# A change to a kernel

A Trainium2 kernel in raw Bass. Each change is traced through the code before it is run; then its result is given, and at the end why.

## The inputs

From the reference program:

~~~python
D_MODEL = 1024
BATCH = 1
SEQ = 256
DEPTH = 1
DEC_BATCH = 1
DEC_SEQ = 1024
PAST_LEN = 256
GRID_W = 64
EPS = 1e-6
D_HY = 512
HY_SHORT = 3
N_BANDS = 8
FILT_EMB = 1 + 2 * N_BANDS
FILT_HID = 64
DECAY_SLOW = -math.log(1e-2) / 1.5
DECAY_FAST = -math.log(1e-2) / 0.3
D_FN = 512
N_FN_GROUPS = 4
FN_GROUP = D_FN // N_FN_GROUPS
D_RG = 1024
N_RG_BLOCKS = 8
RG_BLOCK = D_RG // N_RG_BLOCKS
RG_CONV = 4
RG_C = 8.0
D_FF = -(-8 * D_MODEL // (3 * 256)) * 256
D_IN = 3 * D_HY + D_FN + 2 * D_RG + 3 * D_MODEL
SPLITS = (3 * D_HY, 3 * D_HY + D_FN, 3 * D_HY + D_FN + D_RG, 3 * D_HY + D_FN + 2 * D_RG)
kernel_name = 'hybrid_hyena_fnet_rglru_prefix_step'
_drawn_inputs = setup_inputs
def setup_inputs(seed: int = 0) -> dict:
    key = jax.random.key(seed)
    ks = iter(jax.random.split(key, 48))
    def nrm(shape, scale):
        return jax.random.normal(next(ks), shape, jnp.float32) * scale
    D = D_MODEL
    lam_u = jax.random.uniform(next(ks), (DEPTH, 2, D_RG), jnp.float32, 0.9, 0.999)
    return {
        'x_prompt': nrm((BATCH, SEQ, D), 1.0),
        'x_sample': nrm((DEC_BATCH, DEC_SEQ, D), 1.0),
        'c': nrm((DEC_BATCH, D), 1.0),
        'state_rglru': nrm((DEC_BATCH, DEPTH, 2, D_RG), 0.5),
        'c_ctx': nrm((D,), 1.0),
        'norm1_g': 1.0 + nrm((DEPTH, D), 0.02),
        'norm2_g': 1.0 + nrm((DEPTH, D), 0.02),
        'w_ada': nrm((DEPTH, D, 6 * D), 0.5 * D ** -0.5),
        'b_ada': nrm((DEPTH, 6 * D), 0.01),
        'w_in': nrm((DEPTH, D, D_IN), D ** -0.5),
        'hy_conv_w': nrm((DEPTH, HY_SHORT, 3 * D_HY), HY_SHORT ** -0.5),
        'hy_conv_b': nrm((DEPTH, 3 * D_HY), 0.01),
        'hy_f_w1': nrm((DEPTH, FILT_EMB, FILT_HID), FILT_EMB ** -0.5),
        'hy_f_b1': nrm((DEPTH, FILT_HID), 0.1),
        'hy_f_w2': nrm((DEPTH, FILT_HID, FILT_HID), FILT_HID ** -0.5),
        'hy_f_b2': nrm((DEPTH, FILT_HID), 0.1),
        'hy_f_w3': nrm((DEPTH, FILT_HID, 4 * D_HY), FILT_HID ** -0.5),
        'hy_f_freq': 1.0 + nrm((DEPTH, FILT_HID), 0.1),
        'hy_bias': nrm((DEPTH, 2, D_HY), 0.1),
        'w_a': nrm((DEPTH, D_HY, D), D_HY ** -0.5),
        'w_b': nrm((DEPTH, D_FN, D), D_FN ** -0.5),
        'rg_conv_w': nrm((DEPTH, RG_CONV, D_RG), RG_CONV ** -0.5),
        'rg_conv_b': nrm((DEPTH, D_RG), 0.01),
        'rg_wr': nrm((DEPTH, 2, N_RG_BLOCKS, RG_BLOCK, RG_BLOCK), RG_BLOCK ** -0.5),
        'rg_br': nrm((DEPTH, 2, D_RG), 0.01),
        'rg_wi': nrm((DEPTH, 2, N_RG_BLOCKS, RG_BLOCK, RG_BLOCK), RG_BLOCK ** -0.5),
        'rg_bi': nrm((DEPTH, 2, D_RG), 0.01),
        'rg_lam': jnp.log(lam_u) - jnp.log1p(-lam_u),
        'w_c': nrm((DEPTH, D_RG, D), D_RG ** -0.5),
        'w_o': nrm((DEPTH, D, D), D ** -0.5),
        'w_gu': nrm((DEPTH, D, 2 * D_FF), D ** -0.5),
        'w_down': nrm((DEPTH, D_FF, D), D_FF ** -0.5),
        'final_g': 1.0 + nrm((D,), 0.02),
    }
def setup_inputs(seed=0):
    import zlib
    import numpy as np
    out = dict(_drawn_inputs(seed))
    spreads = {}
    factors = {'state_rglru': 8.0,
     'norm1_g': 3.687,
     'norm2_g': 8.0,
     'rg_br': 29.325,
     'rg_bi': 26.166,
     'final_g': 7.554,
     'rg_conv_b': 6.258}
    for name, (base, spread) in spreads.items():
        noise = np.random.default_rng([zlib.crc32(name.encode()), seed]).standard_normal(out[name].shape)
        drawn = base * np.exp(spread * noise) if base else spread * noise
        out[name] = __import__('jax').numpy.asarray(drawn.astype(out[name].dtype))
    for name, factor in factors.items():
        out[name] = (out[name] * factor).astype(out[name].dtype)
    return out
~~~

## The kernel

This version passes the check below. Parts that the changes do not touch are left out, as marked.

~~~python
import math
from contextlib import ExitStack
import numpy as np
import concourse.bass as bass
from concourse import mybir
F32 = mybir.dt.float32
F32R = mybir.dt.float32r
ALU = mybir.AluOpType
ACT = mybir.ActivationFunctionType
AX_X = mybir.AxisListType.X
P = 128
D = 1024
# ... lines 13 to 16 left out
NT = NL + NC
# ... lines 18 to 29 left out
ADA_FIRST = 8
ROWS_FIRST = ADA_FIRST // 2
# ... lines 32 to 46 left out
R_CONV, R_CONVB, R_BR, R_BI, R_ST = 512, 516, 517, 519, 521
R_ALL = 523
TILES_L1, TILES_L2, TILES_L3 = 16, 16, 24
TILES_A, TILES_C, TILES_O = 4, 8, 8
L2_TILE0 = TILES_L1
L3_TILE0 = L2_TILE0 + TILES_L2
# ... lines 53 to 237 left out
def build_program(nc, dr):
    ctx = ExitStack()
    with ctx:
        def sem(name):
            return ctx.enter_context(nc.semaphore(name))
        def sb(stack, name, shape, dt=F32):
            return stack.enter_context(nc.sbuf_tensor(name, shape, dt))
# ... lines 245 to 247 left out
        st = ExitStack()
# ... lines 249 to 264 left out
        k_bias = sb(ctx, "k_bias", [P, 32])
        sp_w = sb(ctx, "sp_w", [P, 6, 2 * KD])
        sp_pos = sb(ctx, "sp_pos", [P, 2 * KD])
        sp_neg = sb(ctx, "sp_neg", [P, 2 * KD])
        cvec = sb(ctx, "cvec", [P, KD, 2])
        csilu = sb(ctx, "csilu", [P, KD, QUAD])
        banks = ctx.enter_context(nc.psum_tensor("ps", [P, 8 * 512], F32))
        ps = [banks[:, 512 * b:512 * b + 512] for b in range(8)]
        fwd_stack = ExitStack()
        fwd = sb(fwd_stack, "fwd", [P, FH, 3, P])
        filt_ada = sb(fwd_stack, "filt_ada", [P, T])
        h2f = filt_ada[:, 0:HALF_T]
        ada_row = sb(fwd_stack, "ada_row", [P, 512])
        ada_w = [sb(fwd_stack, f"ada_w{s}", [P, KD * 256]) for s in range(2)]
        ident = sb(fwd_stack, "ident", [P, P])
        ada_w += ada_early
        st = ExitStack()
        x_in = sb(st, "x_in", [P, KD, T])
        x_sq_sum = sb(st, "x_sq_sum", [P, T])
        x_sq = [sb(st, f"x_sq{s}", [P, T]) for s in range(2)]
        rstd_ctx = x_sq[1][:, LAT:T]
        f_bias = sb(st, "f_bias", [P, 2])
        u_t = [sb(st, f"u_t{s}", [P, 512]) for s in range(2)]
        rstd_col = sb(st, "rstd_col", [P, 2 * NT])
        rstd_diag = sb(st, "rstd_diag", [P, NT, P])
        f_vec = sb(st, "f_vec", [P, 3])
        f_w1 = sb(st, "f_w1", [FILT_EMB, FILT_HID])
        f_w2 = sb(st, "f_w2", [P, FILT_HID])
        ada_rows = [ada_row] + [sb(st, f"ada_row{r}", [P, 512]) for r in range(1, ROWS_FIRST)]
        st.close()
        st = ExitStack()
        hout = [sb(st, f"hout{s}", [P, T]) for s in range(2)]
        decay = sb(st, "decay", [P, NT, P])
        w3 = sb(st, "w3", [P, 2 * P])
        taps = sb(st, "taps", [P, NT, 2, P])
        tsum = sb(st, "tsum", [P, NT, P])
        kstage = sb(st, "kstage", [P, 2 * FH, P])
        f_a = sb(st, "f_a", [P, 20, P])
        f_t = sb(st, "f_t", [P, 12, P])
        ss_k = sb(st, "ss_k", [P, 2, P])
        taps_sq_b = kstage[:, 0:2 * NT, :]
        st.close()
        st = ExitStack()
        r_b, i_b, a_b = ([sb(st, f"{name}0", [P, T])] for name in ("r_b", "i_b", "a_b"))
# ... lines 309 to 319 stand in the diff
        fn_ch = sb(st, "fn_ch", [P, 4, P])
        fn_t = sb(st, "fn_t", [P, NT, 2, P])
        fn_u = sb(st, "fn_u", [P, NT, P])
        fn_a = sb(st, "fn_a", [P, 20, P])
        fn_c = sb(st, "fn_c", [P, NT, 2, P])
        st.close()
        fn_y = fn_u[:, :, :].rearrange("p n c -> p (n c)")
        fn_tmp = fn_c[:, :, :, :].rearrange("p n d c -> p (n d) c")
        st = ExitStack()
        fwd3 = sb(st, "fwd3", [P, FH, 3, P])
        ident3 = sb(st, "ident3", [P, P])
        inv = sb(st, "inv", [P, FH, 3, P])
        v_b = sb(st, "v_b", [P, T])
        x_b = sb(st, "x_b", [P, T])
        hy_y = sb(st, "hy_y", [P, 20, P])
        g_st = sb(st, "g_st", [P, T])
        z_b = sb(st, "z_b", [P, T])
        sb(st, "under_ztok", [P, 8])
        ztok = sb(st, "ztok", [P, FH, P])
        hy_a = sb(st, "hy_a", [P, 2 * FH, P])
        hy_z = sb(st, "hy_z", [P, 2 * FH, P])
        hy_k = sb(st, "hy_k", [P, 2 * FH, P])
        st.close()
        low_stack = ExitStack()
        z2_hi = sb(low_stack, "z2_hi", [P, 4, T], F32R)
        z2_lo = sb(low_stack, "z2_lo", [P, 4, T], F32R)
        x1 = sb(low_stack, "x1", [P, KD, T])
        st = ExitStack()
        wo_first = [sb(st, "wo_first0", [P, D], F32R)]
        sb(st, "under_side", [P, 136])
        side = [sb(st, f"side{s}", [P, T]) for s in range(2)]
        sb(st, "under_hy_k", [P, 512])
        zraw = [sb(st, f"zraw{s}", [P, T]) for s in range(2)]
        early = ExitStack()
        sb(early, "under_zraw3", [P, 512])
        zraw3 = sb(early, "zraw3", [P, T])
        early.close()
        early = ExitStack()
        wo_first.append(sb(early, "wo_first1", [P, D], F32R))
        early.close()
        sq_end = [sb(st, f"sq_end{s}", [P, 512]) for s in range(2)]
        ident_end = sb(st, "ident_end", [P, P])
        rstd_end = sb(st, "rstd_end", [P, 2 * NT])
# ... lines 363 to 367 left out
        st = ExitStack()
# ... lines 369 to 372 left out
        st = ExitStack()
# ... lines 374 to 391 left out
        rpack_in = [sem(f"rpack_in{s}") for s in range(2)]
        fn_const_in, fn_in, hy_const_in = sem("fn_const_in"), sem("fn_in"), sem("hy_const_in")
# ... lines 394 to 397 left out
        k_stored, zc_stored = sem("k_stored"), sem("zc_stored")
# ... lines 399 to 407 left out
        act_step, dve_step = sem("act_step"), sem("dve_step")
# ... lines 409 to 414 left out
        mod_ready = sem("mod_ready")
        sp_ready = sem("sp_ready")
# ... lines 417 to 429 left out
        xr_ready, xr_used = sem("xr_ready"), sem("xr_used")
        a2_ready = sem("a2_ready")
        m2_ready, root_ready = sem("m2_ready"), sem("root_ready")
        zc_ready, scanned = sem("zc_ready"), sem("scanned")
# ... lines 434 to 453 left out
        ROW_UNIT = tuple(range(5, 5 + ROWS_FIRST))
        TURN_UNIT = 5 + ROWS_FIRST
        u_setup = MixUnits([0] * MIX_BANKS, 6 + ROWS_FIRST)
# ... lines 457 to 491 left out
        def _(sp):
            def load_tile(t, slot):
                sp.dma_start(w_raw[slot][:], stream[t]).then_inc(raw_in[slot], 16)
            def load_ahead(t, slot):
                sp.wait_ge(split_done, t + 1)
                load_tile(t + 2, slot)
            sp.dma_start(feats[:], dr["feats"]).then_inc(filt1_in, 16)
            sp.dma_start(f_w1[:], dr["f_w1"]).then_inc(filt1_in, 16)
            sp.dma_start(f_vec[:], dr["f_vec"]).then_inc(filt_in, 16)
            sp.dma_start(f_w2[:], dr["f_w2"]).then_inc(filt_in, 16)
            sp.dma_start(vec[:], dr["vec"]).then_inc(vec_in, 16)
            sp.dma_start(x_in[:, 0, :], dr["x"][0]).then_inc(x_loaded[0], 16)
            sp.dma_start(cvec[:], dr["cvec"]).then_inc(cvec_in, 16)
            for k in range(1, KD):
                sp.dma_start(x_in[:, k, :], dr["x"][k]).then_inc(x_loaded[k], 16)
            sp.dma_start(ident[:], dr["ident"]).then_inc(ident_in, 16)
            for g in range(ADA_FIRST):
                sp.dma_start(ada_w[g][:], dr["w_ada"][g]).then_inc(ada_in[g], 16)
            load_tile(0, 0)
            load_tile(1, 1)
            sp.dma_start(fwd[:], dr["fwd"]).then_inc(consts_in, 16)
            sp.wait_ge(ada_row_ready, 1)
            for g in range(2):
                sp.dma_start(ada_w[g][:], dr["w_ada"][ADA_FIRST + g]).then_inc(ada_in[g], 16)
            for stored in (k_stored, za_stored, zb_stored, zc_stored, gate_stored, hy_stored[0], hy_stored[1]):
                sp.sem_inc(stored, 16)
            sp.sem_inc(zc_stored, 16)
            sp.wait_ge(h_ready, 3 * KD)
            def load_taps(i):
                sp.dma_start(w3[:], dr["w3"][i]).then_inc(w3_in, 16)
                sp.dma_start(decay[:], dr["decay"][i]).then_inc(decay_in, 16)
            def l1_pass(i, last):
                load_ahead(2 * i + 1, 1)
                if not last:
                    sp.wait_ge(taps_ready, i + 1)
                    load_taps(i + 1)
                sp.wait_ge(hy_conved, 2 * i + 3)
                sp.dma_start(dr["hy_s"][2 * i + 1], hout[1][:]).then_inc(hy_stored[1], 16)
                if not last:
                    load_ahead(2 * i + 2, 0)
                    sp.wait_ge(ada_row_ready, i + (ROWS_FIRST + 1))
                    for g in range(2):
                        sp.dma_start(ada_w[g][:], dr["w_ada"][2 * i + (ADA_FIRST + 2 + g)]).then_inc(ada_in[g], 16)
                    sp.wait_ge(hy_conved, 2 * i + 4)
                    sp.dma_start(dr["hy_s"][2 * i + 2], hout[0][:]).then_inc(hy_stored[0], 16)
# ... lines 537 to 553 stand in the diff
                load_ahead(2 * n + (L2_TILE0 + 1), 1)
                if s:
                    sp.wait_ge(mix_free[u2.bank(FN2_UNIT + 2)], u2.nth(m, FN2_UNIT + 2) + 1)
                    sp.dma_start(dr["zb_s"][m], fn_y).then_inc(zb_stored, 16)
                    sp.wait_ge(zb_stored, 16 * m + 32)
                    if n < KD - 1:
                        sp.dma_start(fn_u[:], dr["hy_s"][m + 13]).then_inc(fn_in, 16)
                    else:
                        sp.dma_start(ident3[:], dr["ident"]).then_inc(hy_const_in, 16)
                        sp.dma_start(fwd3[:], dr["fwd"]).then_inc(hy_const_in, 16)
                        sp.dma_start(inv[:], dr["inv"]).then_inc(hy_const_in, 16)
                        sp.dma_start(v_b[:], dr["hy_s"][0]).then_inc(v_in, 16)
                if n:
                    sp.wait_ge(zc_ready, n + 1)
                if n < KD - 1:
                    sp.dma_start(rpack[1 - s][:], dr["rpack"][n + 1]).then_inc(rpack_in[1 - s], 16)
                if n:
                    sp.wait_ge(zc_stored, 16 * n + 16)
                    sp.dma_start(dr["zc_s"][n - 1], g_ry[1 - s][:]).then_inc(zc_stored, 16)
# ... lines 573 to 578 stand in the diff
                buf, loaded, _, splits = raw_z(n)
                if splits:
                    sp.wait_ge(z_split, splits)
                sp.dma_start(buf[:], src).then_inc(loaded, 16)
            def load_side(n, src):
                if 2 <= n < 10:
                    for b in range(3):
                        sp.wait_ge(*branch_free(n - 2, b))
                elif n >= 10:
                    sp.wait_ge(side_used, n - 9)
                sp.dma_start(side[n % 2][:], src).then_inc(side_in[n % 2], 16)
            z_src = [dr["zb_s"][c] for c in range(4)] + [dr["zc_s"][n] for n in range(8)] + \
                    [dr["za_s"][c] for c in range(4)]
            gate_src = [dr["gate_s"][8 + m] for m in range(8)] + [dr["gate_s"][16 + m] for m in range(8)] + \
                       [dr["gate_s"][m] for m in range(8)]
            def store_gate(c, j):
                for b in range(3):
                    sp.wait_ge(proj_free[b], 6 * c + (L3_TILE0 + j + 2))
                sp.dma_start(dr["gate_s"][6 * c + j], g_st[:]).then_inc(gate_stored, 16)
            def l3_pass(c, first, last):
                t = 6 * c + L3_TILE0
                for order in range(2):
                    load_ahead(t + 3 * order, 3 * order % 2)
                    store_gate(c, 3 * order)
                    if first and order == 0:
                        sp.wait_ge(zc_ready, KD + 1)
                        sp.wait_ge(zc_stored, 16 * KD + 16)
                        sp.dma_start(dr["zc_s"][KD - 1], g_ry[1][:]).then_inc(zc_stored, 16)
                        sp.dma_start(dr["state_out"], fin[:]).then_inc(fin_stored, 16)
                        sp.wait_ge(zc_stored, 16 * (2 + KD))
                    sp.wait_ge(z_ready, 2 * c + (order + 1))
                    sp.dma_start(x_b[:], dr["hy_s"][c + (4 + 4 * order)]).then_inc(xg_in, 16)
                    sp.dma_start(hy_k[:], dr["k_s"][c + 4 * order]).then_inc(k_in, 16)
                    if order == 1 and not last:
                        sp.dma_start(v_b[:], dr["hy_s"][c + 1]).then_inc(v_in, 16)
                    if order == 1 and last:
                        load_z(2, dr["zb_s"][2])
                        load_z(3, dr["zb_s"][3])
                    for g in range(3):
                        j = 3 * order + g
                        if g:
                            load_ahead(t + j, j % 2)
                            store_gate(c, j)
                        if last and order == 1 and g == 1:
# ... lines 623 to 667 left out
        def _(pool):
# ... lines 669 to 672 left out
            for ready in [hy_conved, xr_ready, zc_ready, z_ready] + f_free:
                pool.sem_inc(ready, 1)
            pool.sem_inc(scanned, 2)
# ... lines 676 to 709 left out
        def _(pe):
# ... lines 711 to 734 left out
            def ada_row_unit(units, it, j, slots, loads):
                out, done = mix_unit(units, it, j)
                for n, slot in enumerate(slots):
                    pe.wait_ge(ada_in[slot], loads)
# ... lines 739 to 759 left out
            def row_turn(r):
# ... lines 761 to 767 left out
                if r == ROWS_FIRST - 1:
# ... lines 769 to 807 left out
            def taps_units(units, it, j0, loads):
                pe.wait_ge(w3_in, loads)
# ... lines 810 to 821 left out
            def l1_pass(i, units, it, last):
# ... lines 823 to 835 left out
                ada_turn_unit(units, it, 8, i + (ROWS_FIRST + 1), 0, 512)
# ... lines 837 to 845 left out
            def fnet_channels(c):
                pe.wait_ge(fn_const_in, 32)
                pe.wait_ge(fna_ready, c + 1)
                for j in range(5):
                    out, done = mix_unit(u2, c, FN1_UNIT + j)
                    for s in range(2):
# ... lines 852 to 860 left out
                        for n, (place, m) in enumerate(terms):
                            ins = mm(o, fn_a[:, place, :], fn_ch[:, m:m + 2, :], start=n == 0,
                                     stop=n == len(terms) - 1)
                    ins.then_inc(done, 1)
            def fnet_tokens(c):
                for j in range(5):
                    pe.wait_ge(mix_free[u2.bank(FN1_UNIT + j)], u2.nth(c, FN1_UNIT + j) + 1)
                for j in range(3):
                    out, done = mix_unit(u2, c, FN2_UNIT + j)
                    for f in range(4 * j, min(4 * j + 4, NT)):
                        for part in range(2):
                            ins = mm(out[:, (f % 4) * P:(f % 4 + 1) * P], fn_c[:, f, part, :],
                                     fn_t[:, f, part, :], start=part == 0, stop=part == 1)
                    ins.then_inc(done, 1)
            def l2_pair(m, first):
                for s in range(2):
                    n = 2 * m + s
                    if not (first and s == 0):
                        projection_tile(2 * n + L2_TILE0, 0)
                    if s == 1:
                        fnet_tokens(m)
                    projection_tile(2 * n + (L2_TILE0 + 1), 1)
                    pe.wait_ge(xr_ready, n + 2)
                    pe.wait_ge(rpack_in[s], 16 * m + 16)
                    for j in range(12):
                        out, done = mix_unit(u2, m, RG_UNIT[s] + j)
                        a, e, _ = PIECES[j % 3]
                        mm(out[:, 0:e - a], rpack[s][:, (j // 3) * P:(j // 3 + 1) * P], xr[:, a:e],
# ... lines 889 to 1088 left out
        def _(act):
# ... lines 1090 to 1110 left out
            def take_row(r):
                src, free = take_mix(u_setup, 0, ROW_UNIT[r])
                own(fn(ada_rows[r][:, :], src[:, :], ACT.Copy))
                act.sem_inc(free, 1)
                act.sem_inc(ada_row_ready, 1)
# ... lines 1116 to 1127 left out
            act.sem_inc(free, 1)
            act.sem_inc(rms_ready, 1)
# ... lines 1130 to 1172 left out
                for b, (a, e, seq) in enumerate(PIECES):
                    src, free = take_proj(use, b)
                    at = PAD_CTX if seq else PAD_LAT + a
                    fn(dst[:, at:at + e - a], src[:, 0:e - a], ACT.Copy).then_inc(free, 1)
            def taps_squares(i):
                act.wait_ge(taps_ready, i + 1)
                act.wait_ge(k_stored, 16 * i + 16)
                fn(taps_sq_b, taps[:, :, :, :].rearrange("p n d c -> p (n d) c"), ACT.Square).then_inc(taps_sq, 1)
            def take_k(units, it, unit, j, imag):
                src, free = take_mix(units, it, unit)
                base = FH * imag + 4 * j
                fn(kstage[:, base:base + 4, :].rearrange("p a c -> p (a c)"), src, ACT.Copy).then_inc(free, 1)
            def l1_pass(i, units, it, last):
                conv_base(2 * i + 1, 1)
                src, free = take_mix(units, it, 0)
                act.wait_ge(mod_ready, i + ROWS_FIRST)
                own(fn(ada_row[:, :], src[:, :], ACT.Copy))
                act.sem_inc(free, 1)
                act.sem_inc(ada_row_ready, 1)
                act.wait_ge(ss_ready, i + 1)
                for j in range(3):
                    take_k(units, it, 1 + j, j, 0)
                if not last:
                    conv_base(2 * i + 2, 0)
                else:
                    act.wait_ge(rin_zero, 1)
                    into_padded(L2_TILE0 + 1, rin)
                src, free = take_mix(units, it, 4)
                fn(k_root[:, bass.ds(i, 1), :], src[:, 0:4].unsqueeze(1), ACT.Sqrt, bias=eps[:, 0:1]).then_inc(free, 1)
                for j in range(3):
                    take_k(units, it, 5 + j, j, 1)
                for j in (1, 2, 3, 5, 6, 7):
                    mix_taken(units, it, j)
                act.sem_inc(k_ready, 1)
                if not last:
                    taps_squares(i + 1)
                own.restart()
            conv_base(0, 0)
            taps_squares(0)
            with act.Fori(0, 7) as i:
                l1_pass(i, u1, i, False)
            l1_pass(7, u1_last, 0, True)
            act.wait_ge(sp_ready, 1)
            fn(sp_w[:, 2, :], sp_w[:, 1, :], ACT.Exp).then_inc(sp_act, 1)
            act.wait_ge(sp_ready, 2)
            fn(sp_w[:, 4, :], sp_w[:, 3, :], ACT.Ln).then_inc(sp_act, 1)
            act.wait_ge(k_stored, 16 * 9)
            def take_fnet_channels(c):
                for j in range(5):
                    src, free = take_mix(u2, c, FN1_UNIT + j)
                    fn(fn_c[:, 2 * j:2 * j + 2, :, :].rearrange("p a b c -> p (a b c)"), src[:, 0:512],
                       ACT.Copy).then_inc(free, 1)
            def take_fnet_tokens(c):
                for j in range(3):
                    src, free = take_mix(u2, c, FN2_UNIT + j)
                    if j < 2:
                        dst = fn_y[:, 0:LAT].rearrange("p (f k) -> p k f", k=NL)[:, 4 * j:4 * j + 4, :]
                        src = src[:, 0:512].rearrange("p (k f) -> p k f", k=4)
                    else:
                        for q in range(2):
                            mix_taken(u2, c, FN2_UNIT + q)
                        dst = fn_y[:, LAT:T].rearrange("p (f k) -> p k f", k=NC)
                        src = src[:, 0:256].rearrange("p (k f) -> p k f", k=2)
                    fn(dst, src, ACT.Copy).then_inc(free, 1)
            def l2_pair(m, first):
                for s in range(2):
                    n = 2 * m + s
                    if not (first and s == 0):
                        act.wait_ge(xr_ready, n + 1)
                        into_padded(2 * n + (L2_TILE0 + 1), rin)
                    if s == 1:
                        take_fnet_tokens(m)
                    act.wait_ge(zc_stored, 16 * n + 16)
                    for b, (a, e, _) in enumerate(PIECES):
                        src, free = take_proj(2 * n + (L2_TILE0 + 2), b)
                        fn(g_ry[s][:, a:e], src[:, 0:e - a], ACT.Gelu_apprx_tanh).then_inc(free, 1)
                    for q in range(2):
                        act.wait_ge(hy_stored[q], 16 * (1 + TILES_L1 // 2))
                    for j in range(12):
                        d, which = j // 6, j // 3 % 2
                        a, e, _ = PIECES[j % 3]
                        if j % 6 == 0:
                            act.wait_ge(scanned, 2 * n + (d + 1))
                        src, free = take_mix(u2, m, RG_UNIT[s] + j)
                        bias = (R_BR, R_BI)[which] + d
                        fn((r_b, i_b)[which][d][:, a:e], src[:, 0:e - a], ACT.Sigmoid,
                           bias=rpack[s][:, bias:bias + 1]).then_inc(free, 1)
                    for d in range(2):
                        for j in range(3):
                            mix_taken(u2, m, RG_UNIT[s] + 6 * d + j)
                        if d == 0:
                            act.wait_ge(zc_ready, n + 1)
# ... lines 1265 to 1282 left out
            def l3_pass(c, first, last):
                for order in range(2):
# ... lines 1285 to 1292 left out
                    if order == 0:
                        act.wait_ge(xr_ready, 1 + KD)
# ... lines 1295 to 1456 left out
        def _(dve):
# ... lines 1458 to 1464 left out
            def mix_taken(units, it, j):
                dve.wait_ge(mix_free[units.bank(j)], units.nth(it, j) + 1)
            def proj_taken(use):
                for b in range(3):
                    dve.wait_ge(proj_free[b], use + 1)
            dve.wait_ge(filt_in, 32)
            ts(f_bias[:, :], f_vec[:, 0:2], f_vec[:, 2:3], None, ALU.mult).then_inc(f_bias_set, 1)
            def sum_square(k):
                dve.wait_ge(sq_ready, k + 1)
                if k >= 2:
                    dve.wait_ge(x_sq_summed, k - 1)
                tt(x_sq_sum[:], x_sq_sum[:], x_sq[k % 2][:], ALU.add).then_inc(x_sq_summed, 1)
            def reduce_angle(layer):
                for j in range(2):
                    mix_taken(u_setup, 0, FILT_UNIT[2 * layer + j])
                x, n = arg[:, :], turns[:, :]
                own(ts(n, x, 1.0 / (2 * math.pi), ROUND, ALU.mult, ALU.add))
                own(ts(n, n, ROUND, None, ALU.subtract))
                for part in TWO_PI:
                    own(stt(x, n, -part, x, ALU.mult, ALU.add))
                ts(x, x, PI_BELOW, -PI_BELOW, ALU.min, ALU.max).then_inc(arg_ready, 1)
            def softplus(part):
                w = [sp_w[:, n, :] for n in range(6)]
                if part == 0:
                    dve.wait_ge(vec_in, 16)
                    lam = vec[:, V_LAM:V_LAM + 16]
                    own(ts(w[0], lam, -1.0, None, ALU.mult))
                    own(tt(w[1], lam, w[0], ALU.min))
                    own(ts(w[0], w[0], 0.0, None, ALU.max))
                    dve.sem_inc(sp_ready, 1)
                if part == 1:
                    dve.wait_ge(sp_act, 1)
                    own(ts(w[3], w[2], 1.0, None, ALU.add))
                    dve.sem_inc(sp_ready, 1)
                    own(ts(w[5], w[3], 1.0, None, ALU.subtract))
                    own(ts(sp_pos[:], w[5], 0.0, None, ALU.is_equal))
                    own(tt(w[5], w[5], sp_pos[:], ALU.add))
                    own(nc.vector.reciprocal(w[5], w[5]))
                if part == 2:
                    dve.wait_ge(sp_act, 2)
                    own(tt(w[4], w[4], sp_pos[:], ALU.add))
                    own(tt(w[4], w[4], w[5], ALU.mult))
                    own(tt(w[4], w[4], w[2], ALU.mult))
                    own(tt(w[4], w[4], w[0], ALU.add))
                    own(ts(sp_pos[:], w[4], RG_C, None, ALU.mult))
                    own(ts(sp_neg[:], w[4], -RG_C, None, ALU.mult))
            for k in range(1, KD):
                sum_square(k)
            reduce_angle(0)
            dve.wait_ge(rms_ready, 1)
            own(nc.vector.reciprocal(rstd_col[:, :], rstd_col[:, :]))
            dve.wait_ge(ident_in, 16)
            tt(rstd_diag[:, :, :], ident[:, :].unsqueeze(1).to_broadcast([P, NT, P]),
               rstd_col[:, :].rearrange("p (t s) -> p t s", s=2)[:, :, 0:1].to_broadcast([P, NT, P]),
               ALU.mult).then_inc(diag_ready, 1)
            def ada_add(units, it, j, group, n):
                src, free = take_mix(units, it, j)
                tt(mod[:, bass.ds(2 * group, n), :], src[:, 0:2 * n].rearrange("p (a b) -> p a b", a=n),
                   vec[:, bass.ds(2 * group + V_BADA, n)].unsqueeze(2).to_broadcast([P, n, 2]),
                   ALU.add).then_inc(free, 1)
                dve.wait_ge(free, units.nth(it, j) + 1)
                dve.sem_inc(mod_ready, 1)
            reduce_angle(1)
            for p in range(2):
                a, e, _ = PIECES[p]
                dve.wait_ge(proj_done[p], 1)
                for k in range(KD):
                    dve.wait_ge(x_loaded[k], 16)
                    own.add(tt(x_in[:, k, a:e], x_in[:, k, a:e], ps[p], ALU.mult))
                own.settle()
                dve.sem_inc(proj_free[p], 1)
            dve.wait_ge(vec_in, 16)
            src, free = take_mix(u_setup, 0, TURN_UNIT)
            own(tt(mod[:, 0:4 * ROWS_FIRST, :], src[:, 0:8 * ROWS_FIRST].rearrange("p (a b) -> p a b", b=2),
                   vec[:, V_BADA:V_BADA + 4 * ROWS_FIRST].unsqueeze(2).to_broadcast([P, 4 * ROWS_FIRST, 2]), ALU.add))
            dve.sem_inc(free, 1)
            dve.sem_inc(mod_ready, ROWS_FIRST)
            def norm_scale(gain, scale_chunk):
                for s in range(2):
                    own(stt(norm_a[:, :, s], mod[:, scale_chunk:scale_chunk + KD, s], 1.0,
                            vec[:, gain:gain + KD], ALU.add, ALU.mult))
            def norm_piece(p, x, root, u_at, shift_chunk, made, rounded, ready):
                a, e, seq = PIECES[p]
                for k in range(KD + 1):
                    if k < KD:
                        if KD * p + k >= 2:
                            dve.wait_ge(ready, KD * p + k - 1)
                        stt(u_at(k, a, e), x[:, k, a:e], norm_a[:, k, seq:seq + 1], root, ALU.mult,
                            ALU.mult).then_inc(made, 1)
                    if k:
                        dve.wait_ge(rounded, KD * p + k)
                        stt(h_lo[:, k - 1, a:e], u_at(k - 1, a, e), mod[:, shift_chunk + k - 1, seq:seq + 1],
                            h_hi[:, k - 1, a:e].bitcast(F32), ALU.add, ALU.subtract).then_inc(ready, 1)
            norm_scale(V_N1, KD)
            dve.sem_inc(norm_ready, 1)
# ... lines 1560 to 1587 left out
            def conv_sides(tile, s):
# ... lines 1589 to 1598 left out
                for b in range(3):
                    dve.sem_inc(proj_free[b], 1)
                dve.sem_inc(hy_conved, 1)
            def depthwise(out, src, taps_at, bias, count, left, last_sem):
                for a, e, seq in SEQS:
                    at = (PAD_CTX if seq else PAD_LAT) - left
                    own.add(ts(out[:, a:e], src[:, at:at + e - a], taps_at(0), bias, ALU.mult, ALU.add))
                own.settle()
                for k in range(1, count):
                    for a, e, seq in SEQS:
                        at = (PAD_CTX if seq else PAD_LAT) - left + k
                        own.add(stt(out[:, a:e], src[:, at:at + e - a], taps_at(k), out[:, a:e],
                                    ALU.mult, ALU.add))
                    own.settle()
                dve.sem_inc(last_sem, 1)
            def first_stage(src, dst, tmp):
                out = spectrum_places(dst)
                real_dft_even(bf, places(src, P), places(tmp, P), out)
                real_dft_odd(bf, places(src, P), places(tmp, P), out)
                real_dft_context(bf, places(src, P, NL), out)
                own.settle()
            def make_taps(units, it, j0, loads):
                dve.wait_ge(decay_in, loads)
                for j in range(5):
                    src, free = take_mix(units, it, j0 + j)
                    for s in range(2):
                        tile = 2 * j + s
                        ins = tt(taps[:, tile, :, :], src[:, 256 * s:256 * s + 256].rearrange("p (d c) -> p d c", d=2),
                                 decay[:, tile, :].unsqueeze(1).to_broadcast([P, 2, P]), ALU.mult)
                        if s == 0:
                            own(ins)
                    ins.then_inc(free, 1)
                for j in range(5):
                    mix_taken(units, it, j0 + j)
                own(nc.vector.memset(taps[0:1, 0, 1, :], 0.0))
                own(nc.vector.memset(taps[0:1, NL, 1, :], 0.0))
                dve.sem_inc(taps_ready, 1)
            def l1_pass(i, units, it, last):
                conv_sides(2 * i + 1, 1)
                sum_squares(i)
                own(tt(tsum[:, :, :], taps[:, :, 0, :], taps[:, :, 1, :], ALU.subtract))
                for j in range(3):
                    dve.wait_ge(mix_done[units.bank(1 + j)], units.nth(it, 1 + j) + 1)
                first_stage(tsum, f_a, f_t)
                dve.sem_inc(fa_ready, 1)
                if not last:
# ... lines 1645 to 1655 stand in the diff
                dve.sem_inc(rin_zero, 1)
            def sum_squares(i):
                dve.wait_ge(taps_sq, i + 1)
                sq = taps_sq_b
                own.loose(tt(sq[:, 0:8, :], sq[:, 0:8, :], sq[:, 8:16, :], ALU.add))
                own.loose(tt(sq[:, 16:18, :], sq[:, 16:18, :], sq[:, 18:20, :], ALU.add))
                own.loose(tt(sq[:, 0:4, :], sq[:, 0:4, :], sq[:, 4:8, :], ALU.add))
                own.loose(tt(ss_k[:, 1, :], sq[:, 16, :], sq[:, 17, :], ALU.add))
                own(tt(sq[:, 0:2, :], sq[:, 0:2, :], sq[:, 2:4, :], ALU.add))
                own(tt(ss_k[:, 0, :], sq[:, 0, :], sq[:, 1, :], ALU.add))
                dve.sem_inc(ss_ready, 1)
            def even_stage():
                own(tt(tsum[:, :, :], taps[:, :, 0, :], taps[:, :, 1, :], ALU.add))
                first_stage(tsum, f_a, f_t)
                dve.sem_inc(fa_ready, 1)
            conv_sides(0, 0)
            make_taps(u_taps, 0, 0, 16)
            even_stage()
            own.restart()
            with dve.Fori(0, 7) as i:
                l1_pass(i, u1, i, False)
            l1_pass(7, u1_last, 0, True)
            for part in range(3):
                softplus(part)
            mix_taken(u1_last, 0, 4)
            roots = k_root[:, :, :]
            own(tt(k_bias[:].rearrange("p (n s) -> p n s", s=4), roots,
                   vec[:, V_HB:V_HB + 8].unsqueeze(2).to_broadcast([P, 8, 4]), ALU.mult))
            own(nc.vector.reciprocal(k_scale[:], roots.rearrange("p n s -> p (n s)")))
            own.restart()
            def fnet_first_stage(c):
                dve.wait_ge(fn_in, 16 * c + 16)
                out = spectrum_places(fn_a)
                real_dft_even(bf, places(fn_u, P), places(fn_tmp, P), out)
                bf.add(fn_a[:, 9, :], fn_u[:, NL, :], fn_u[:, NL + 1, :])
# ... lines 1691 to 1701 stand in the diff
                own(nc.vector.memset(r_b[d][:, first:first + 1], 1.0))
                own(tt(i_b[d][:], r_b[d][:], i_b[d][:], ALU.mult))
                for a, e, seq in SEQS:
                    step = slice(a, e) if d == 0 else (slice(e - 1, a - 1, -1) if a else slice(e - 1, None, -1))
                    start = 0.0 if seq else rpack[s][:, R_ST + d:R_ST + d + 1]
                    own.add(nc.vector.tensor_tensor_scan(t_b[d][:, step], a_b[d][:, step], i_b[d][:, step],
                                                         start, ALU.mult, ALU.add))
                own.settle()
                dve.sem_inc(scanned, 1)
            def l2_pair(m, last):
                for s in range(2):
                    n = 2 * m + s
                    if s and not last:
                        fnet_first_stage(m + 1)
                    for d in range(2):
                        for j in range(3):
                            mix_taken(u2, m, RG_UNIT[s] + 6 * d + 3 + j)
                        own.add(tt(i_b[d][:], i_b[d][:], xr[:], ALU.mult))
                        dve.wait_ge(a2_ready, 2 * n + (d + 1))
                        stt(r_b[d][:], r_b[d][:], 1.0, t_b[d][:], ALU.add, ALU.mult).then_inc(m2_ready, 1)
                    own.settle()
                    dve.sem_inc(xr_used, 1)
                    scan_part(n, s, 0)
                    if not (last and s):
                        conv_chunk(n + 1, 1 - s, 16 * m + 16 * (s + 1))
                    scan_part(n, s, 1)
                    own.add(nc.vector.tensor_copy(fin[:, bass.ds(n, 1), 0], t_b[0][:, T - 1:T]))
                    own.add(nc.vector.tensor_copy(fin[:, bass.ds(n, 1), 1], t_b[1][:, LAT:LAT + 1]))
                    own.settle()
                    own(tt(t_b[0][:], t_b[0][:], t_b[1][:], ALU.add))
                    proj_taken(2 * n + (L2_TILE0 + 2))
# ... lines 1733 to 1739 stand in the diff
                l2_pair(m, False)
            l2_pair(KD // 2 - 1, True)
            def split_z(n):
                at = Z_ORDER.index(n)
                if n == 3:
                    dve.wait_ge(z_split, at)
                dve.wait_ge(zhi_ready, at + 1)
                if 4 <= n < 12:
                    hi, lo = h_hi[:, n - 4, :], h_lo[:, n - 4, :]
                else:
                    hi, lo = z2_hi[:, n % 12, :], z2_lo[:, n % 12, :]
                tt(lo, raw_z(n)[0][:], hi.bitcast(F32), ALU.subtract).then_inc(z_split, 1)
            def l3_pass(c, last):
                for order in range(2):
                    j0 = 14 * order
                    spectrum = spectrum_places(hy_a)
                    for j in range(2):
                        mix_taken(u3, c, j0 + j)
                    real_dft_even(bf, places(ztok, P), places(hy_y, P), spectrum)
                    mix_taken(u3, c, j0 + 2)
                    real_dft_context(bf, places(ztok, P, NL), spectrum)
                    own.settle()
                    dve.sem_inc(hya_ready, 1)
                    real_dft_odd(bf, places(ztok, P), places(hy_y, P), spectrum)
                    own.settle()
                    dve.sem_inc(hya_ready, 1)
                    dve.wait_ge(k_in, 32 * c + 16 * (order + 1))
                    for n, (_, at) in enumerate(BLOCKS):
                        mix_taken(u3, c, j0 + 3 + 2 * n)
                        mix_taken(u3, c, j0 + 4 + 2 * n)
                        re, im = hy_z[:, 0:FH, :][:, at, :], hy_z[:, FH:2 * FH, :][:, at, :]
                        k_re, k_im = hy_k[:, 0:FH, :][:, at, :], hy_k[:, FH:2 * FH, :][:, at, :]
                        rr, ii, ir = ztok[:, 0:4, :], ztok[:, 4:8, :], ztok[:, 8:12, :]
                        own.add(tt(ii, im, k_im, ALU.mult))
                        own.add(tt(ir, im, k_re, ALU.mult))
                        own(tt(rr, re, k_re, ALU.mult))
                        own.add(tt(im, re, k_im, ALU.mult))
                        own.settle()
                        own.add(tt(re, rr, ii, ALU.subtract))
                        own.add(tt(im, im, ir, ALU.add))
                        own.settle()
                        if n:
                            dve.sem_inc(y_ready, 1)
# ... lines 1783 to 1806 left out
                    dve.sem_inc(z_ready, 1)
# ... lines 1808 to 1978 left out
def dft_constants():
# ... lines 1980 to 1992 left out
    fn_ch = np.stack([np.sin(angle), np.cos(angle), -np.sin(angle), -np.cos(angle)], axis=1)
    fn_t = np.zeros((P, NT, 2, P))
    for m in range(NT):
# ... lines 1996 to 1998 left out
        fn_t[:, m] = np.stack([np.cos(angle), np.sin(angle)], axis=1) / np.sqrt(length * P)
    return [a.astype(np.float32) for a in (fwd, inv, fn_ch, fn_t)]
# ... lines 2001 to 2017 left out
def kernel(x_prompt, x_sample, c, state_rglru, c_ctx, norm1_g, norm2_g, w_ada, b_ada, w_in,
# ... lines 2019 to 2023 left out
    fwd, inv, fn_ch, fn_t = dft_constants()
# ... lines 2025 to 2053 left out
    rpack = np.concatenate([mats, vectors], axis=2)
    w3 = np.asarray(hy_f_w3)[0].reshape(FILT_HID, 2, 2, CH, P).transpose(1, 3, 0, 2, 4).reshape(8, FILT_HID, 2 * P)
    arrays = {
# ... lines 2057 to 2062 left out
        "rpack": rpack,
# ... lines 2064 to 2073 left out
        "fn_ch": fn_ch,
        "fn_t": fn_t,
# ... lines 2076 to 2078 left out
    dr = {k: nc.dram_tensor(f"in_{k}", v.shape, F32, kind="ExternalInput").ap() for k, v in arrays.items()}
    for name, shape in (("y", (P, KD, T)), ("state_out", (P, KD, 2))):
        dr[name] = nc.dram_tensor(f"out_{name}", shape, F32, kind="ExternalOutput").ap()
    for name, shape in SCRATCH:
        dr[name] = nc.dram_tensor(f"scratch_{name}", shape, F32).ap()
# ... lines 2084 to 2088 left out
~~~

## The check

Each version is built for the chip and then run in the instruction-level simulator with its race detector on. The run must end, and the outputs must be finite and agree with the reference within bounds. A version can fail by a data race, a semaphore race, a deadlock, NaN or inf, wrong values, a read of memory that it has not written, or a refusal by the build. The simulator fills memory that was never written with NaN and refuses most reads of bytes that still belong to an earlier tile.

## Change 1, to the kernel above

~~~diff
--- before.py
+++ after.py
@@ -309,11 +309,13 @@
         rin = sb(st, "rin", [P, PAD_T])
         g_ry = [sb(st, "g_ry0", [P, T])]
         xr = sb(st, "xr", [P, T])
-        rpack = [sb(st, f"rpack{s}", [P, R_ALL]) for s in range(2)]
+        for s in range(2):
+            sb(st, f"under_r_b{s}", [P, R_ALL])
         for buf, name in ((r_b, "r_b"), (i_b, "i_b"), (a_b, "a_b")):
             buf.append(sb(st, f"{name}1", [P, T]))
         t_b = [sb(st, f"t_b{d}", [P, T]) for d in range(2)]
         g_ry.append(sb(st, "g_ry1", [P, T]))
+        rpack = [sb(st, f"rpack{s}", [P, R_ALL]) for s in range(2)]
         st.close()
         fwd_stack.close()
         st = ExitStack()
@@ -537,17 +539,13 @@
                 sp.wait_ge(k_ready, i + 1)
                 sp.dma_start(dr["k_s"][i], kstage[:]).then_inc(k_stored, 16)
             load_taps(0)
+            sp.dma_start(rpack[0][:], dr["rpack"][0]).then_inc(rpack_in[0], 16)
             load_ahead(0, 0)
             sp.wait_ge(hy_conved, 2)
             sp.dma_start(dr["hy_s"][0], hout[0][:]).then_inc(hy_stored[0], 16)
             with sp.Fori(0, 7) as i:
                 l1_pass(i, False)
             l1_pass(7, True)
-            sp.wait_ge(mod_ready, ROWS_FIRST + 8)
-            sp.wait_ge(k_stored, 16 * 9)
-            sp.dma_start(rpack[0][:], dr["rpack"][0]).then_inc(rpack_in[0], 16)
-            sp.dma_start(fn_ch[:], dr["fn_ch"]).then_inc(fn_const_in, 16)
-            sp.dma_start(fn_t[:], dr["fn_t"]).then_inc(fn_const_in, 16)
             def l2_chunk(n):
                 m, s = n // 2, n % 2
                 load_ahead(2 * n + L2_TILE0, 0)
@@ -573,6 +571,9 @@
             for s in range(2):
                 sp.wait_ge(hy_stored[s], 16 * (1 + TILES_L1 // 2))
             sp.dma_start(fn_u[:], dr["hy_s"][12]).then_inc(fn_in, 16)
+            sp.dma_start(fn_ch[:], dr["fn_ch"]).then_inc(fn_const_in, 16)
+            sp.dma_start(fn_t[:], dr["fn_t"]).then_inc(fn_const_in, 16)
+            sp.wait_ge(k_stored, 16 * 9)
             for n in range(KD):
                 l2_chunk(n)
             def load_z(n, src):
@@ -1645,11 +1646,17 @@
                     conv_sides(2 * i + 2, 0)
                 else:
                     zero_edges()
+                    conv_chunk(0, 0, 16)
                 ada_add(units, it, 8, 2 * i + ADA_FIRST, 4)
                 if not last:
                     make_taps(units, it, 9, 16 * i + 32)
                     even_stage()
                 own.restart()
+            def conv_chunk(n, s, loads):
+                proj_taken(2 * n + (L2_TILE0 + 1))
+                dve.wait_ge(rpack_in[s], loads)
+                depthwise(xr, rin, lambda k: rpack[s][:, R_CONV + k:R_CONV + k + 1],
+                          rpack[s][:, R_CONVB:R_CONVB + 1], 4, 2, xr_ready)
             def zero_edges():
                 for a, e in ((0, PAD_LAT), (PAD_LAT + LAT, PAD_CTX), (PAD_CTX + CTX, PAD_T)):
                     own(nc.vector.memset(rin[:, a:e], 0.0))
@@ -1691,11 +1698,6 @@
                 bf.sub(fn_a[:, 10, :], fn_u[:, NL, :], fn_u[:, NL + 1, :])
                 own.settle()
                 dve.sem_inc(fna_ready, 1)
-            def conv_chunk(n, s, loads):
-                proj_taken(2 * n + (L2_TILE0 + 1))
-                dve.wait_ge(rpack_in[s], loads)
-                depthwise(xr, rin, lambda k: rpack[s][:, R_CONV + k:R_CONV + k + 1],
-                          rpack[s][:, R_CONVB:R_CONVB + 1], 4, 2, xr_ready)
             def scan_part(n, s, d):
                 dve.wait_ge(root_ready, 2 * n + (d + 1))
                 first = LAT if d == 0 else T - 1
@@ -1733,7 +1735,6 @@
                     own(tt(g_ry[s][:], t_b[0][:], g_ry[s][:], ALU.mult))
                     dve.sem_inc(zc_ready, 1)
                     own.restart()
-            conv_chunk(0, 0, 16)
             fnet_first_stage(0)
             own.restart()
             with dve.Fori(0, KD // 2 - 1) as m:
~~~

### Trace

1. Hunks in order.
 - Allocation: two `under_r_b` placeholders of R_ALL floats take rpack's old place; `rpack` now follows `g_ry1`.
 - SP, first: the `rpack[0]` load moves up behind `load_taps(0)`. The waits on `mod_ready` and `k_stored`, and the `fn_ch` and `fn_t` loads, leave this spot.
 - SP, second: `fn_ch` and `fn_t` load after `fn_u`, and `k_stored` 16*9 is awaited only then.
 - DVE: `conv_chunk(0, 0, 16)` runs in the last `l1_pass`, after `zero_edges()`; its definition moves up and the old call goes.

2. Bytes, from the start of the stacks above fwd_stack. T = 1280, so a [P, T] tile is 5120 B. ztok is sliced to 12 and `take_k` fills 12 places per half, so FH is taken as 12. L1: hout to 10240, decay 15360, w3 16384, taps 26624, tsum 31744, kstage 44032, f_a 54272, f_t 60416, ss_k 61440. L2: r_b0, i_b0, a_b0 to 15360; rin about 5150 (PAD_T is unseen); g_ry0 to about 25.6 K; xr to about 30.75 K; placeholders to 34.9 K; three `1` buffers to 50.3 K; t_b to 60.5 K; g_ry1 to 65.65 K; rpack[0] to 67.75 K; rpack[1] to 69.84 K.

3. Does the early load hit a live L1 buffer? L1 ends at 61440 and rpack[0] starts near 65650, so no L1 tile is under it. The setup stack reaches about 72290, so space does not grow past it. Under rpack[0] lie f_w1, f_w2 and ada_row1.

4. Are those setup reads over? The load follows `sp.wait_ge(h_ready, 3 * KD)`. DVE makes h only after `take_mix(u_setup, 0, TURN_UNIT)`, which needs PE's turned rows, and after `reduce_angle(1)`, which needs the second filter product. PE has therefore finished with ada_rows, f_w1 and f_w2. The same wait orders `load_taps`.

5. Does the moved `conv_chunk` write xr over live bytes? xr (about 25.6 to 30.75 K) covers the end of taps and most of tsum, but stops short of kstage at 31744, which SP still stores from. In pass 7 DVE has waited `taps_sq` 8 in `sum_squares`, formed tsum, and settled `first_stage`, whose outputs go to f_a. No further `make_taps` follows in the last pass. xr is free.

6. Can it block? It waits proj_free 18 and `rpack_in[0]` 16. The load was issued long before. proj_free comes from ACT's `into_padded(L2_TILE0 + 1, rin)`, which needs `rin_zero` (incremented inside `zero_edges`, just ahead), `mod_ready` 11 (4 rows plus passes 0 to 6), `ss_ready` 8 and units 1 to 3. None needs the `ada_add` now queued behind. Earlier passes hold `conv_sides(2 * i + 2, 0)` at this spot, awaiting the matching projection. PE's last-pass order is left out; only a dependence on `ada_add` 7 would matter, and ACT takes the projection before units 4 to 7. `xr_ready` still reaches 2, as PE's `n + 2` asks. The later `def` is bound before `l1_pass` is called.

7. Do `fn_u`, `fn_ch` and `fn_t` overwrite a live fwd? These tiles start where fwd did: fn_ch to 2048, fn_t to 12288, fn_u to 17408, against fwd's 18432. The `k_stored` wait now comes later. Yet `l1_pass(7)` on SP ends with `sp.wait_ge(k_ready, i + 1)`, value 8, and ACT raises that only after `mix_taken` on units 1, 2, 3, 5, 6, 7. PE's fwd products are complete by then, so the store's own completion is not needed for these bytes.

8. Was `mod_ready` 12 needed? fn_a and fn_c lie over the end of fwd, filt_ada, ada_row and ada_w. DVE writes them in `fnet_first_stage(0)`, after its own pass-7 `ada_add`, which consumed PE's last turn, and after `fn_in`, which carries `k_ready`. fn_ch and fn_t touch only fwd. ACT keeps its own `k_stored` 16*9 wait before L2 writes over kstage.

9. rpack[1] and L3. rpack[1]'s first load lands on dead ada_rows; n = 1 reloads rpack[0] after `zc_ready` 2, when chunk 0 is finished. In L3 coordinates rpack lies near 108.2 to 112.3 K, touching hy_k (98.8 to 111.1 K) and later zraw3. The hy_k load follows `sp.wait_ge(zc_ready, KD + 1)`, after the last scan, gate and matmul reading rpack; zraw3 loads only in the last L3 pass.

10. Counts: fn_const_in totals 32, fn_in starts at 16, rpack_in[0] at 16 and then 32. Each matches its wait with no second load in flight ahead of it.

11. No fault found. The riskiest access is the DMA of fn_ch, fn_t and fn_u onto fwd before `k_stored`; `sp.wait_ge(k_ready, i + 1)` closes it. The remaining doubt is the unseen PE order and the omitted sizes. The forecast is a pass.

Verdict before the run: it passes the check (chance of passing: 86 in 100).

### Result

The version failed with a data race.

~~~text
RaceCondition: Single-core race (core 0)
READ(sp_neg) without proper synchronization with prior op WRITE(sp_neg) which is DVE instruction #962, but this READ is only synchronized with DVE instructions through #952.
Prior Instruction I-9650 : DVE TensorScalarPtr wait:S[dve_step]>=13 out=[dt.float32@sp_neg_set:[[16, 128], [1, 16]]] in=[dt.float32@sp_w_set+64:[[96, 128], [1, 16]], -8] op0=AluOpType.mult reverse0=False op1=AluOpType.bypass reverse1=False apply_transpose=False is_tensor_scalar_addr=False is_scalar_tensor_tensor=False is_tensor_tensor_scan=False negate_second_output=False  update:S[dve_step]++1
Current Instruction I-7657 : ACT Activation wait:S[zc_ready]>=1 out=[dt.float32@a_b0_set:[[1280, 128], [1, 1280]]] in=[dt.float32@r_b0_set:[[1280, 128], [1, 1280]], 0, dt.float32@sp_neg_set:[[16, 128], [1, 1]], 0] func=ActivationFunctionType.Exp  update:S[act_step]++1
~~~

## Trying a fix

ACT's `Exp` I-7657 (scale `sp_neg`, wait `zc_ready` 1, already met by Pool's initial increment) reads what DVE #962 writes. ACT knows DVE only through #952, the `w[3]` add behind `sp_ready` 2; four more ops of part 1 and six of part 2 lead to #962. Before, `conv_chunk(0, 0, 16)` stood after `softplus`, so its `xr_ready` 2, awaited by PE before the gate products ACT takes, also covered `sp_neg`. The call added to the last `l1_pass` raises it before `softplus`. A repair must signal the end of part 2 itself: a third `sp_ready`, awaited by ACT once before L2. Moving the convolution back would undo the change. This covers `sp_pos` too; `k_bias` and `k_scale`, written next, likely have only L3 readers, behind later DVE signals.

~~~diff
--- before.py
+++ after.py
@@ -1218,4 +1218,5 @@
             act.wait_ge(sp_ready, 2)
             fn(sp_w[:, 4, :], sp_w[:, 3, :], ACT.Ln).then_inc(sp_act, 1)
+            act.wait_ge(sp_ready, 3)
             act.wait_ge(k_stored, 16 * 9)
             def take_fnet_channels(c):
@@ -1510,4 +1511,5 @@
                     own(ts(sp_pos[:], w[4], RG_C, None, ALU.mult))
                     own(ts(sp_neg[:], w[4], -RG_C, None, ALU.mult))
+                    dve.sem_inc(sp_ready, 1)
             for k in range(1, KD):
                 sum_square(k)
~~~

The third increment follows the settled `sp_neg` write, and ACT waits for it before any L2 gate. It cannot deadlock: part 2 needs only `sp_act` 2, which ACT has raised. It is ordered after ACT's wait for `sp_ready` 2 through `sp_act`, so the counts do not race. The remaining risk is a later fault hidden by this one, around the moved `rpack` in L3 or another reader that leaned on `xr_ready`; this is judged small. Chance of passing: 87 in 100.

The patched version passed the check.

The pass confirms that a third `sp_ready` increment, awaited by ACT, orders the `sp_neg` write before the Exp, and no second fault showed (the patched version was not run on a chip). It cures the fault and keeps the whole change. ACT's first L2 Gelu and Sigmoid can no longer overlap softplus part 2. The try says that a repair must signal the end of part 2 itself, which is too strict: any DVE increment after part 2 that ACT awaits before the Exp would cover the write. That `k_bias` and `k_scale` have only L3 readers remains a guess at left-out lines.

## Why change 1 failed

The rule comes from the Trainium skill (The Big Picture): engines run in parallel, and only semaphores order them. The hazard is therefore real on a chip. Whether a run on a chip would read old bytes of `sp_neg` is not known (not run).

Before the change the protection was indirect, through `pe.wait_ge(xr_ready, n + 2)` and then the RG units. ACT's printed `scanned` waits of chunk 0 add nothing, since `pool.sem_inc(scanned, 2)` meets them in advance.

The trace in hindsight. Step 6 fell short. Its sentence "`xr_ready` still reaches 2, as PE's `n + 2` asks" is true, but it checks only that the count arrives, not what the increment had certified. The step looked for waits that could block, and did not ask which writes an earlier increment leaves uncovered. No step visited `softplus`, `sp_pos` or `sp_neg`.

The printed code showed the writing side of the gap; the Exp that reads `sp_neg` stands in lines left out. `dve.sem_inc(sp_ready, 1)` appeared only in parts 0 and 1, and ACT's highest printed wait on it was `act.wait_ge(sp_ready, 2)`, until the patched version added a third of each.

Steps 3, 5 and 7, on the bytes of `rpack`, `xr` and the fwd area, hold with the sizes they take. Step 11's "No fault found" and its forecast of a pass are false, and its riskiest access, the DMA onto fwd, was not the one that failed.

To carry over. When a block with a semaphore increment moves earlier on its engine, list every write and read it now precedes and find, for each conflicting access by another engine or a DMA that must come later, a wait that still covers it, discounting waits met by initial increments.
